# A change to a kernel

A Trainium2 kernel in raw Bass. Each change is traced through the code before it is run; then its result is given, and at the end why.

## The inputs

From the reference program:

~~~python
D_MODEL = 1024
BATCH = 1
SEQ = 256
DEPTH = 2
CHUNK = 64
SB_BLOCK = 128
EPS = 1e-6
GLA_HEADS = 4
GLA_HEAD_K = 64
GLA_HEAD_V = 128
GLA_DK = GLA_HEADS * GLA_HEAD_K
GLA_DV = GLA_HEADS * GLA_HEAD_V
GLA_GATE_RANK = 16
GLA_GATE_NORMALIZER = 16.0
SB_HEADS = 8
SB_HEAD_DIM = 64
SB_D = SB_HEADS * SB_HEAD_DIM
MIX_WIDTH = GLA_DV + SB_D
IN_WIDTH = 2 * GLA_DK + 2 * GLA_DV + GLA_GATE_RANK + 3 * SB_D
CONV_WIDTH = 31
D_FF = -(-8 * D_MODEL // (3 * 256)) * 256
N_EVEN = (DEPTH + 1) // 2
N_ODD = DEPTH // 2
DEPTH_2 = 1
RET_HEADS = 4
RET_QK_DIM = 256
RET_V_DIM = 256
RET_QK = RET_HEADS * RET_QK_DIM
RET_V = RET_HEADS * RET_V_DIM
POOL_WINDOWS = (2, 4, 8, 16)
POOL_GROUPS = 4
POOL_GROUP_DIM = 256
POOL_WIDTH = POOL_GROUPS * POOL_GROUP_DIM
N_BRANCH = 2
IN_WIDTH_2 = 2 * RET_QK + 2 * RET_V + POOL_WIDTH + N_BRANCH * D_MODEL
D_FF_2 = 2816
ROPE_BASE = 10000.0
NORM_EPS = 1e-6
FFN_RES_WEIGHT = 0.5
_drawn_inputs = setup_inputs
def setup_inputs(seed=0):
    out = dict(first_inputs(seed))
    for name, value in second_inputs(seed + 1).items():
        if name != "x":
            out[name + "_2"] = value
    return out
def setup_inputs(seed=0):
    import zlib
    import numpy as np
    out = dict(_drawn_inputs(seed))
    spreads = {}
    factors = {'hy_sb_q_norm': 4.607,
     'hy_sb_k_norm': 5.044,
     'cv_b_pw1': 5.343,
     'cv_ln_b': 5.667,
     'cv_b_pw2': 3.514,
     'norm_ffn1_2': 8.0,
     'norm_mix_2': 5.706,
     'gate_bias_2': 8.0,
     'pool_scale_2': 25.351,
     'norm_ffn2_2': 29.088,
     'norm_final_2': 8.269}
    for name, (base, spread) in spreads.items():
        noise = np.random.default_rng([zlib.crc32(name.encode()), seed]).standard_normal(out[name].shape)
        drawn = base * np.exp(spread * noise) if base else spread * noise
        out[name] = __import__('jax').numpy.asarray(drawn.astype(out[name].dtype))
    for name, factor in factors.items():
        out[name] = (out[name] * factor).astype(out[name].dtype)
    return out
~~~

## The kernel

This version passes the check below. Parts that the changes do not touch are left out, as marked.

~~~python
from contextlib import ExitStack
import concourse.bass as bass
from concourse import mybir
P = 128
D = 1024
T = 256
FC = 11
FAST = 8
UC = 2048
R = 4
S = 4
PIECES = {0: 4, 1: 2, 2: 2}
# ... lines 13 to 25 left out
class Signals:
# ... lines 27 to 36 left out
    def up(self, name, *key, by=1):
        n = self.made[name] = self.made.get(name, 0) + by
        if key:
            assert self.counting or self.value[name, key] == n
            self.value[name, key] = n
        return self.sem(name), by
    def at(self, name, *key):
        name, key = self.same.get((name, key), (name, key))
        if self.counting:
            return self.sem(name), self.value.get((name, key), 1)
        return self.sem(name), self.value[name, key]
    def last(self, name):
        return self.sem(name), self.made[name]
    def alias(self, name, key, other, other_key):
        self.same[name, key] = other, other_key
class Banks:
    def __init__(self, signals):
        self.s, self.of, self.before = signals, {}, {}
# ... lines 55 to 57 left out
    def take(self, b, *key):
        self.of[key], self.before[key] = b, self.uses[b]
        self.uses[b] += 1
        return b
# ... lines 62 to 64 left out
    def room(self, *key):
        return self.s.sem(f"empty{self.of[key]}"), self.before[key]
    def full(self, *key):
        return self.s.up(f"full{self.of[key]}", *key)
    def filled(self, *key):
        return self.s.at(f"full{self.of[key]}", *key)
    def empty(self, *key):
        name = f"empty{self.of[key]}"
        self.s.value[name, key] = self.before[key] + 1
        return self.s.sem(name), 1
# ... lines 75 to 78 left out
        self.engine, self.met = engine, {}
    def wait_ge(self, sem, value):
        if self.met.get(sem.name, 0) < value:
            self.met[sem.name] = value
            self.engine.wait_ge(sem, value)
# ... lines 84 to 88 left out
def build(nc, xin, wst, wg, wg2, cst, par, brow, cosin, rmask, pmat, dft, w_dw, b_dw, out):
    NU = wst.shape[0]
    assert NU == sum(UNITS.values())
    with ExitStack() as ctx:
        def sb(name, shape, dt=F32):
            return ctx.enter_context(nc.sbuf_tensor(name, shape, dt))
        sig = Signals(nc, ctx)
        banks = Banks(sig)
        raw = sb("raw", [P, R, UC])
        whi = sb("whi", [P, S, UC], F32R)
        wlo = sb("wlo", [P, S, UC], F32R)
# ... lines 100 to 109 left out
        AR = sb("AR", [P, 14080])
# ... lines 111 to 113 left out
        ps = [ctx.enter_context(nc.psum_tensor(f"ps{i}", [P, 512], F32)) for i in range(8)]
# ... lines 115 to 118 left out
        rstd, ss = st[:, 0:2], st[:, 2:4]
        junk = AR[:, 13056:14080]
# ... lines 121 to 138 left out
        def tcols(t):
            return slice(P * t, P * t + P)
# ... lines 141 to 149 left out
        def hi(e, q, v):
            if v < NU:
                q.wait_ge(*sig.at("raw%d" % (v % R), v))
                if v >= S:
                    q.wait_ge(*sig.at("used", v - S))
                e.copy(whi[:, v % S, :], raw[:, v % R, :]).then_inc(*sig.up("hi", v))
        def lo(e, q, v):
            if v < NU:
                q.wait_ge(*sig.at("hi", v))
                if v >= S:
                    q.wait_ge(*sig.at("used", v - S))
# ... lines 161 to 165 left out
        def hi_piece(e, q, v, n, k):
            q.wait_ge(*sig.at(f"raw{v}_{k}", v, k))
            s, cols = piece(v, n, k)
            e.copy(whi[:, s, cols], raw[:, s, cols]).then_inc(*sig.up("hi_piece", v, k))
        def lo_piece(e, q, v, n, k):
            s, cols = piece(v, n, k)
# ... lines 172 to 176 left out
        def lo_quarter(e, q, v, k, ready="hi"):
            q.wait_ge(*sig.at(ready, v))
            if v >= S:
                q.wait_ge(*sig.at("used", v - S))
            cols = slice(UC // 4 * k, UC // 4 * k + UC // 4)
            e.scalar_tensor_tensor(out=wlo[:, v % S, cols], in0=raw[:, v % R, cols], scalar=1.0,
                                   in1=whi[:, v % S, cols].bitcast(F32), op0=ALU.mult,
                                   op1=ALU.subtract).then_inc(*sig.up("lo", v) if k == 3 else sig.up("lo_quarter", v, k))
        def hi_half(e, q, v, k):
# ... lines 186 to 188 left out
            if v >= S:
                q.wait_ge(*sig.at("used", v - S))
            cols = slice(UC // 2 * k, UC // 2 * k + UC // 2)
            e.copy(whi[:, v % S, cols], raw[:, v % R, cols]).then_inc(*sig.up("hi", v) if k else sig.up("hi_half", v))
        def mm3(e, o, ah, al, bh, bl, start, stop, skip=False):
            e.matmul(o, ah, bh, start=start, stop=False, skip_group_check=skip)
            e.matmul(o, ah, bl, start=False, stop=False, skip_group_check=skip)
            return e.matmul(o, al, bh, start=False, stop=stop, skip_group_check=skip)
        def mm(e, o, a, b, start=True, stop=True, skip=False):
            return e.matmul(o, a, b, start=start, stop=stop, skip_group_check=skip)
        def tr(e, o, i):
            return e.transpose(o, i, ident[0:i.shape[0], 0:i.shape[0]])
        def h_at(stage, t, half):
            if stage is None:
                return sig.at(f"x{t}{half}", 0)
            if stage == "bp2":
                return sig.at("h_bias", t, half)
            return banks.emptied("acc", stage, t, half)
        def turn_x(e, q, name, after, t, half, src=None, to="x", ready=None):
            b = banks.take_turn(to, name, t, half)
            q.wait_ge(*banks.room(to, name, t, half))
            q.wait_ge(*(ready or h_at(after, t, half)))
# ... lines 211 to 214 left out
            last.then_inc(*banks.full(to, name, t, half))
        def quarter(e, q, key, u, t, j, b, lh, ll, ready):
            if j == 0:
                banks.take(b, key, t)
                q.wait_ge(*banks.room(key, t))
            q.wait_ge(*ready(t, j))
            for k in range(4):
                q.wait_ge(*(sig.at("lo_piece", u + j, k // 2) if u + j in PIECES else lo_at(u + j)))
                kk = 4 * j + k
                s = (u + j) % S
                last = mm3(e, ps[b][:, :], lh[:, kk, tcols(t)], ll[:, kk, tcols(t)], whi[:, s, 512 * k:512 * k + 512],
                           wlo[:, s, 512 * k:512 * k + 512], kk == 0, kk == 7)
            if j == 1:
                last.then_inc(*banks.full(key, t))
                if t == 1:
                    sig.alias("used", (u + 1,), f"full{b}", (key, t))
            elif t == 1:
                last.then_inc(*sig.up("used", u))
        def x_of(name):
            return lambda t, j: banks.emptied("x", name, t, j)
        def chunk(e, q, key, u, ready, bank=(4, 5), lh=xh, ll=xl):
            for t in range(2):
                for j in range(2):
                    quarter(e, q, key, u, t, j, bank[t], lh, ll, ready)
        def out_part(e, q, stage, u, t, k0, lh, ll, acc, first=False, last=False, high=None, low=None):
            q.wait_ge(*(sig.at("hi", u) if low else lo_at(u)))
            if first:
                for half in range(2):
                    banks.take(acc[half], "acc", stage, t, half)
                    q.wait_ge(*banks.room("acc", stage, t, half))
            parts = [(k, half, slice(1024 * k + 512 * half, 1024 * k + 512 * half + 512)) for k in range(2)
                     for half in range(2)]
            if low and first:
                for k, half, c in parts:
                    q.wait_ge(*(high if k else sig.at("first_silu", 0)))
                    mm(e, ps[acc[half]][:, :], lh[:, k0 + k, tcols(t)], whi[:, u % S, c], k == 0, False)
                for k, half, c in parts[0:2]:
                    q.wait_ge(*sig.at("lo_quarter", u, half))
                    mm(e, ps[acc[half]][:, :], lh[:, k0 + k, tcols(t)], wlo[:, u % S, c], False, False)
                q.wait_ge(*low)
                for k, half, c in parts:
                    mm(e, ps[acc[half]][:, :], ll[:, k0 + k, tcols(t)], whi[:, u % S, c], False, False)
                q.wait_ge(*lo_at(u))
                for k, half, c in parts[2:4]:
                    end = mm(e, ps[acc[half]][:, :], lh[:, k0 + k, tcols(t)], wlo[:, u % S, c], False, False)
            elif low:
                q.wait_ge(*high)
                for k, half, c in parts:
                    mm(e, ps[acc[half]][:, :], lh[:, k0 + k, tcols(t)], whi[:, u % S, c], False, False)
                q.wait_ge(*low)
                for k, half, c in parts:
                    mm(e, ps[acc[half]][:, :], ll[:, k0 + k, tcols(t)], whi[:, u % S, c], False, False)
# ... lines 267 to 278 stand in the diff
                    sig.alias("used", (u,), f"full{acc[1]}", ("acc", stage, t, 1))
            elif t == 1:
                end.then_inc(*sig.up("used", u))
        ACC = ((0, 1), (2, 3))
        def xh_at(name, t, half):
            return sig.at("first_high", 0) if (name, t, half) == ("mix0", 0, 0) else sig.at("xh", name, t, half)
        def norm_act(e, q, name, after, t, x_free=None):
            for half in range(2):
                norm_half_act(e, q, name, t, half, x_free)
            norm_square(e, q, name, after, t)
        def norm_half_act(e, q, name, t, half, x_free=None):
            q.wait_ge(*banks.filled("x", name, t, half))
            if x_free:
                q.wait_ge(*x_free)
            b = banks.of["x", name, t, half]
            for i in range(4):
                k = 4 * half + i
                last = e.activation(xh[:, k, tcols(t)], ps[b][:, 128 * i:128 * i + 128], ACT.Copy, bias=0.0,
                                    scale=parm(name, k))
            last.then_inc(*sig.up("xh", name, t, half))
        def norm_square(e, q, name, after, t):
            for half in range(2):
                q.wait_ge(*h_at(after, t, half))
            if "sumsq" in sig.made:
                q.wait_ge(*sig.last("sumsq"))
            e.activation(junk, h[:, t, :], ACT.Square, bias=0.0, scale=1.0,
                         accum_out=ss[:, t:t + 1]).then_inc(*sig.up("sumsq", name, t))
        def norm_half_dve(e, q, name, t, half):
            q.wait_ge(*xh_at(name, t, half))
            b = banks.of["x", name, t, half]
            for i in range(4):
                k = 4 * half + i
                last = e.scalar_tensor_tensor(out=xl[:, k, tcols(t)], in0=ps[b][:, 128 * i:128 * i + 128],
                                              scalar=parm(name, k), in1=xh[:, k, tcols(t)].bitcast(F32), op0=ALU.mult,
                                              op1=ALU.subtract)
            last.then_inc(*banks.empty("x", name, t, half))
        def norm_var(e, q, name, t):
            q.wait_ge(*sig.at("sumsq", name, t))
            e.tensor_scalar(rstd[:, t:t + 1], ss[:, t:t + 1], 1.0 / D, EPS, ALU.mult,
                            ALU.add).then_inc(*sig.up("var", name, t))
# ... lines 319 to 324 left out
        def norm_pool(e, q, name, t):
            q.wait_ge(*sig.at("var", name, t))
            root(e, q, rstd[:, t:t + 1], 1, "rstd", name, t)
        def residual(e, q, stage, before, t, acc, combined=None):
            q.wait_ge(*banks.filled("acc", stage, t, 1))
            for half in range(2):
                cols = slice(512 * half, 512 * half + 512)
                q.wait_ge(*(sig.at("combined", combined, t, half) if combined else h_at(before, t, half)))
                e.tensor_tensor(h[:, t, cols], ps[acc[half]][:, :], h[:, t, cols], ALU.add).then_inc(*banks.empty("acc", stage, t, half))
        def split_turned_act(e, q, to, name, t, half, dh, gain=None, y_free=None):
# ... lines 335 to 338 left out
            if gain is None:
                a = e.activation(dh[:, 4 * half:4 * half + 4, tcols(t)],
                                 ps[b][:, :].rearrange("p (k c) -> p k c", k=4), ACT.Copy, bias=0.0, scale=1.0)
            else:
                for i in range(4):
                    a = e.activation(dh[:, 4 * half + i, tcols(t)], ps[b][:, 128 * i:128 * i + 128], ACT.Copy, bias=0.0,
                                     scale=gain)
            a.then_inc(*sig.up("turned_hi", to, name, t, half))
        def split_turned_dve(e, q, to, name, t, half, dh, dl, gain=None):
            q.wait_ge(*sig.at("turned_hi", to, name, t, half))
            b = banks.of[to, name, t, half]
            if gain is None:
                at = (slice(None), slice(4 * half, 4 * half + 4), tcols(t))
                d = e.tensor_tensor(dl[at], ps[b][:, :].rearrange("p (k c) -> p k c", k=4), dh[at].bitcast(F32),
                                    ALU.subtract)
            else:
                for i in range(4):
                    at = (slice(None), 4 * half + i, tcols(t))
# ... lines 357 to 359 left out
        FF = {"ffn0": ("ff0", 1.0, "hy", "mix1", "mix0"), "ffn1": ("ff1", 1.0, "cv", "n1", "mix1"),
              "n1": ("ffa", 0.5, "ffn1", "nm", "ffn1"), "n2": ("ffb", 0.5, "ret", None, "ret")}
# ... lines 362 to 374 left out
        def tensor_hidden(e, q, f, j):
            b = banks.take(7 if 0 < j <= FAST else 6, "hid", f, j)
            q.wait_ge(*banks.room("hid", f, j))
# ... lines 378 to 381 left out
            last.then_inc(*banks.full("hid", f, j))
        def tensor_fast(e, q, f, u, j, products):
            s = u % S
            b11, t1, b21, b22 = (slice(512 * k, 512 * k + 512) for k in range(4))
            for p in products:
# ... lines 387 to 389 left out
                if j == 0:
                    banks.take(b, "fast", f, p)
                    q.wait_ge(*banks.room("fast", f, p))
# ... lines 393 to 400 left out
                if j == FAST - 1:
                    last.then_inc(*banks.full("fast", f, p))
                elif p == 6:
                    last.then_inc(*sig.up("used", u))
# ... lines 405 to 451 left out
        def scalar_gate_ffn(e, q, f, j, t):
            key = f"{f}_in{j}"
            q.wait_ge(*banks.filled(key, t))
            q.wait_ge(*sig.at("rstd", f, t))
            if j:
                q.wait_ge(*sig.at("hid", f, j - 1, t))
            e.activation(sil[:, t, :], ps[banks.of[key, t]][:, 0:256], ACT.Silu, bias=0.0,
                         scale=rstd[:, t:t + 1]).then_inc(*sig.up("sil", f, j, t))
        def scalar_hidden(e, q, f, j):
            q.wait_ge(*banks.filled("hid", f, j))
            q.wait_ge(*sig.at("used", ff_down(U[FF[f][0]], FAST - 2 if j < FAST + 2 else FAST - 1)))
            k0 = 2 * (j % 4)
            e.activation(yh[:, k0:k0 + 2, :], halves(banks.of["hid", f, j]), ACT.Copy, bias=0.0,
                         scale=1.0).then_inc(*sig.up("yh", f, j))
        def scalar_turned(e, q, f, j):
# ... lines 467 to 476 left out
            if j >= 2:
                q.wait_ge(*sig.at("used", ff_down(U[FF[f][0]], j - 2)))
# ... lines 479 to 484 left out
        def scalar_mixed(e, q, f, j):
            v = ff_down(U[FF[f][0]], j)
            q.wait_ge(*sig.at("mixed", v, 3))
            q.wait_ge(*(sig.at("used", ff_down(U[FF[f][0]], j - 1)) if j else sig.at("y_free", FF[f][4])))
            e.copy(mixh, mix).then_inc(*sig.up("mixed_hi", v))
        def scalar_ffn(e, q, f):
# ... lines 491 to 518 left out
            e.activation(fastw[0], ps[FAST_BANK[0]][:, :], ACT.Copy, bias=0.0, scale=1.0).then_inc(*banks.empty("fast", f, 0))
# ... lines 520 to 543 left out
        def vector_gate_ffn(e, q, f, j, t):
# ... lines 545 to 547 left out
            q.wait_ge(*sig.at("rstd", f, t))
            if weight != 1.0:
                scale = st[:, 92 + t:93 + t]
                if j == 0:
                    e.tensor_scalar(scale, rstd[:, t:t + 1], weight, None, ALU.mult).then_inc(*sig.up("scale", f, t))
# ... lines 553 to 560 left out
        def vector_hidden(e, q, f, j):
            k0 = 2 * (j % 4)
# ... lines 563 to 599 left out
        def vector_combine(e, q, f, steps):
            before = FF[f][2]
            c0, c1 = fastw
            def product(p):
                return ps[FAST_BANK[p]][:, :]
            def part(t, half):
                q.wait_ge(*h_at(before, t, half))
                q.wait_ge(*banks.filled("x", f, t, half))
                q.wait_ge(*sig.at("sumsq", f, t))
                return h[:, t, 512 * half:512 * half + 512]
            for step in steps:
                if step == 0:
                    q.wait_ge(*banks.filled("fast", f, 1))
                    o = part(0, 0)
                    e.tensor_tensor(o, product(1), o, ALU.add).then_inc(*banks.empty("fast", f, 1))
                if step == 1:
# ... lines 616 to 618 left out
                    e.tensor_tensor(o, o, c0, ALU.add).then_inc(*sig.up("combined", f, 0, 0))
                    q.wait_ge(*sig.at("combined", f, 0, 0))
                    q.wait_ge(*banks.filled("fast", f, 5))
                    e.tensor_tensor(c0, product(5), c0, ALU.add).then_inc(*banks.empty("fast", f, 5))
                    q.wait_ge(*banks.emptied("fast", f, 5))
                    q.wait_ge(*banks.filled("fast", f, 6))
                    e.tensor_tensor(c1, product(6), c0, ALU.add).then_inc(*banks.empty("fast", f, 6))
                if step == 2:
                    q.wait_ge(*banks.emptied("fast", f, 6))
                    q.wait_ge(*banks.filled("fast", f, 4))
                    e.tensor_tensor(c0, product(4), c0, ALU.add).then_inc(*sig.up("v"))
                    o = part(1, 0)
                    e.tensor_tensor(o, o, c1, ALU.add).then_inc(*sig.up("v"))
                    o = part(1, 1)
                    e.tensor_tensor(o, o, c1, ALU.add).then_inc(*sig.up("v"))
                    q.wait_ge(*sig.last("v"))
                    o = part(0, 1)
                    e.tensor_tensor(o, o, c0, ALU.add).then_inc(*sig.up("v"))
# ... lines 637 to 641 left out
                    e.tensor_tensor(o, product(4), o, ALU.add).then_inc(*banks.empty("fast", f, 4))
# ... lines 643 to 646 left out
                    e.tensor_tensor(o, product(2), o, ALU.add).then_inc(*banks.empty("fast", f, 2))
# ... lines 648 to 716 left out
        def gpsimd_ffn(e, q, f):
# ... lines 718 to 720 left out
            for j in range(FAST):
# ... lines 722 to 725 left out
                e.tensor_tensor(s1, a21, a22, ALU.add).then_inc(*sig.up("sum1", f, j))
# ... lines 727 to 757 left out
        def tensor_heads(e, q, name, t):
            b = banks.take_turn("turned", name, t)
            q.wait_ge(*banks.room("turned", name, t))
# ... lines 761 to 763 left out
            last.then_inc(*banks.full("turned", name, t))
        def scalar_heads(e, q, name, t):
            q.wait_ge(*banks.filled(name, t))
            q.wait_ge(*sig.at("rstd", "mix0", t))
            if name == "sk":
                q.wait_ge(*sig.at("heads", "sq", t))
            e.activation(sqn[:, t, :], ps[banks.of[name, t]][:, :], ACT.Copy, bias=0.0,
                         scale=rstd[:, t:t + 1]).then_inc(*banks.empty(name, t))
        def vector_heads(e, q, name, t):
# ... lines 773 to 777 left out
            e.tensor_reduce(s8, tp.rearrange("p (h d) -> p h d", h=8), AXX, ALU.add).then_inc(*sig.up("v"))
            q.wait_ge(*sig.last("v"))
            e.tensor_scalar(s8, s8, 1.0 / 64, EPS, ALU.mult, ALU.add).then_inc(*sig.up("heads_var", name, t))
# ... lines 781 to 796 left out
        def scalar_plain(e, q, name, t):
            q.wait_ge(*banks.filled(name, t))
            e.activation(PLAIN[name][:, t, :], ps[4 + t][:, :], ACT.Copy, bias=0.0,
                         scale=rstd[:, t:t + 1]).then_inc(*banks.empty(name, t))
        def tensor_gate_rank(e, q):
            b = banks.take_turn("glT")
            q.wait_ge(*banks.room("glT"))
# ... lines 804 to 814 left out
            last.then_inc(*banks.full("glT"))
        def scalar_gate_rank(e, q):
            q.wait_ge(*banks.filled("glT"))
            q.wait_ge(*sig.last("sumsq"))
            e.activation(glT, ps[banks.of["glT",]][:, 0:256], ACT.Copy, bias=0.0, scale=1.0).then_inc(*banks.empty("glT"))
        def tensor_gate_log(e, q):
            b = banks.take_turn("gate_log")
            q.wait_ge(*banks.room("gate_log"))
# ... lines 823 to 826 left out
            last.then_inc(*banks.full("gate_log"))
        def vector_gate_log(e, q):
# ... lines 829 to 831 left out
            for t in range(2):
                q.wait_ge(*sig.at("rstd", "mix0", t))
# ... lines 834 to 836 left out
        def scalar_gate_log(e, q):
# ... lines 838 to 840 left out
            e.activation(e1, la2, ACT.Abs, bias=0.0, scale=1.0).then_inc(*sig.up("a"))
            q.wait_ge(*sig.last("a"))
            e.activation(e1, e1, ACT.Exp, bias=0.0, scale=-1.0).then_inc(*sig.up("a"))
            q.wait_ge(*sig.last("a"))
            e.activation(e1, e1, ACT.Ln, bias=1.0, scale=1.0).then_inc(*sig.up("gate_ln", 0))
# ... lines 846 to 849 left out
        def tensor_decays(e, q):
            b = banks.take_turn("rest")
            q.wait_ge(*banks.room("rest"))
# ... lines 853 to 855 left out
            last.then_inc(*banks.full("rest"))
            b = banks.take_turn("decay")
            q.wait_ge(*banks.room("decay"))
# ... lines 859 to 862 left out
            last.then_inc(*banks.full("decay"))
        def scalar_decays(e, q):
            q.wait_ge(*banks.filled("rest"))
            q.wait_ge(*sig.at("log_a", 0))
            e.activation(e1, ps[banks.of["rest",]][:, :], ACT.Exp, bias=0.0, scale=1.0 / 16).then_inc(*banks.empty("rest"))
# ... lines 868 to 872 left out
        def tensor_z_scores(e, q, pair):
            heads = (2 * pair, 2 * pair + 1)
            for i in heads:
                banks.take(i % 2, "z", i)
                q.wait_ge(*banks.room("z", i))
# ... lines 878 to 880 left out
            for s0, t0 in ((0, 0), (128, 128)):
                for i in heads:
                    rows = slice(64 * (i % 2), 64 * (i % 2) + 64)
                    last = mm(e, ps[i % 2][:, t0 + s0:t0 + s0 + 256 - t0], skT[rows, pair, s0:s0 + 128], sqT[rows, pair, t0:256])
                    if s0:
                        last.then_inc(*banks.full("z", i))
        def scalar_z_scores(e, q, i):
# ... lines 888 to 893 left out
            e.activation(w, ps[i % 2][:, 0:384], ACT.Abs, bias=0.0, scale=1.0).then_inc(*sig.up("a"))
            q.wait_ge(*sig.last("a"))
            e.activation(w, w, ACT.Exp, bias=0.0, scale=-1.0).then_inc(*sig.up("a"))
            q.wait_ge(*sig.last("a"))
            e.activation(w, w, ACT.Ln, bias=1.0, scale=1.0).then_inc(*sig.up("z_ln", i))
# ... lines 899 to 921 left out
        def tensor_z_between(e, q, i):
            bt = ps[i % 2]
            banks.take(i % 2, "between", i)
            q.wait_ge(*banks.room("between", i))
# ... lines 926 to 931 left out
            last.then_inc(*banks.full("between", i))
        def vector_z_between(e, q, i):
            ls, kp, w = zbufs[i % 2]
            q.wait_ge(*banks.filled("between", i))
            e.tensor_tensor(w, ls, ps[i % 2][:, 0:384], ALU.add).then_inc(*banks.empty("between", i))
        def scalar_z_between(e, q, i):
            w = zbufs[i % 2][2]
            q.wait_ge(*banks.emptied("between", i))
            e.activation(w, w, ACT.Exp, bias=0.0, scale=1.0).then_inc(*sig.up("z_exp", i))
# ... lines 941 to 944 left out
        def tensor_z_values(e, q, pair):
            heads = (2 * pair, 2 * pair + 1)
            bk, c0 = 2 + pair // 2, 256 * (pair % 2)
            if pair % 2 == 0:
                banks.take(bk, "sb", pair // 2)
                q.wait_ge(*banks.room("sb", pair // 2))
# ... lines 951 to 959 left out
            last.then_inc(*(banks.full("sb", pair // 2) if pair % 2 else sig.up("z_read", pair)))
# ... lines 961 to 969 left out
        def tensor_turn_q(e, q):
            b = banks.take_turn("gqT")
            q.wait_ge(*banks.room("gqT"))
# ... lines 973 to 978 left out
            last.then_inc(*banks.full("gqT"))
# ... lines 980 to 989 left out
        def tensor_state(e, q, t):
            bank = [banks.take_turn("update", 2 * t + c) for c in range(2)]
            for c in range(2):
                q.wait_ge(*banks.room("update", 2 * t + c))
# ... lines 994 to 1106 left out
            tensor_low(e, q, 1, 0, (2, 3)).then_inc(*sig.up("used", 0))
# ... lines 1108 to 1486 left out
        def freq_at(c, m):
            if c == 0:
                b, c0, group = (6, 7, 3)[m], 0, m
            else:
                b, c0, group = (None, (6, 7), (4, 5))[c][m // 2], 256 * (m % 2), m // 2
            return b, c0, group
        def tensor_forward(e, q, c):
            at, n = CH[c]
            for t in range(2):
                for j in range(at // 256, (at + n) // 256):
                    q.wait_ge(*sig.at("u_lo", j, t))
                for m in range(3):
                    b, c0, group = freq_at(c, m)
                    first = m == 0 or freq_at(c, m - 1)[2] != group
# ... lines 1501 to 1509 left out
        def tensor_last_forward(e, q, t, ms):
# ... lines 1511 to 1513 left out
            for m in ms:
                b, c0, group = freq_at(2, m)
                first = m == 0 or freq_at(2, m - 1)[2] != group
# ... lines 1517 to 1524 left out
            for m in ms:
                b, c0, group = freq_at(2, m)
# ... lines 1527 to 1584 left out
        def scalar_freq(e, q, c, parts=(0, 1, 2)):
# ... lines 1586 to 1596 left out
        def vector_freq(e, q, c, parts=(0, 1, 2)):
# ... lines 1598 to 1613 left out
        def vector_stats(e, q, t, part):
            c = max(0, part - 1)
            b, c0 = conv_bank(t, c), 256 if part == 1 else 0
            q.wait_ge(*banks.filled("conv", t, c))
            e.bn_stats(bn[:, t, 6 * part:6 * part + 6], ps[b][:, c0:c0 + 256]).then_inc(*sig.up("bn", t, part))
        def vector_moments(e, q, t):
            for part in range(4):
                q.wait_ge(*sig.at("bn", t, part))
            e.bn_aggr(mv[:, 2 * t:2 * t + 2], bn[:, t, :]).then_inc(*sig.up("v"))
            q.wait_ge(*sig.last("v"))
            e.tensor_scalar(mv[:, 2 * t + 1:2 * t + 2], mv[:, 2 * t + 1:2 * t + 2], EPS, None,
                            ALU.add).then_inc(*sig.up("ln_var", t))
# ... lines 1626 to 1634 left out
        def scalar_normed(e, q, t, c):
# ... lines 1636 to 1638 left out
            for part in range(4):
                q.wait_ge(*sig.at("bn", t, part))
            e.activation(xn[:, t, at:at + n], ps[conv_bank(t, c)][:, 0:n], ACT.Identity, bias=st[:, 88 + t:89 + t],
                         scale=mv[:, 2 * t + 1:2 * t + 2]).then_inc(*banks.empty("conv", t, c))
        def tensor_normed(e, q, t, half):
            b = (4, 6)[t] + half
            banks.take(b, "normed", t, half)
            q.wait_ge(*banks.room("normed", t, half))
# ... lines 1647 to 1651 left out
            last.then_inc(*banks.full("normed", t, half))
        def scalar_silu(e, q, t, c):
# ... lines 1654 to 1657 left out
            if (t, c) == (0, 1):
                for g in range(2):
                    q.wait_ge(*banks.filled("freq", 2, g))
                for k in (0, 1):
                    d = e.activation(yh[:, k, tcols(0)], ps[b][:, P * k:P * k + P], ACT.Silu, scale=parm("ln_g", k),
                                     bias=parm("ln_b", k))
                    d.then_inc(*(sig.up("act_hi", 0, 1) if k else sig.up("first_silu", 0)))
                for k in (0, 1):
                    d = e.activation(act[:, k, tcols(0)], ps[b][:, P * k:P * k + P], ACT.Silu, scale=parm("ln_g", k),
                                     bias=parm("ln_b", k))
# ... lines 1668 to 1687 left out
        def tensor_conv(e, q):
            x = x_of("mix1")
            for j in range(4):
                u = U["pw1"] + 2 * j
                for t in range(2):
                    banks.take(4 + t, "pw1", j, t)
                    for i in range(2):
                        if i == 0:
                            q.wait_ge(*banks.room("pw1", j, t))
# ... lines 1697 to 1703 left out
                        if i == 1:
                            last.then_inc(*banks.full("pw1", j, t))
                        elif t == 1:
                            last.then_inc(*sig.up("used", u))
# ... lines 1708 to 1852 left out
        def gpsimd_conv(e, q):
            norm_pool(e, q, "mix1", 1)
            q.wait_ge(*sig.at("ld_bp2", 0))
            for t in range(2):
                for half in range(2):
                    cols = slice(512 * half, 512 * half + 512)
                    q.wait_ge(*h_at("ffn0", t, half))
                    q.wait_ge(*banks.emptied("x", "mix1", t, half))
                    q.wait_ge(*sig.at("sumsq", "mix1", t))
                    e.tensor_tensor(h[:, t, cols], h[:, t, cols], bp2[:, cols], ALU.add).then_inc(*sig.up("h_bias", t, half))
# ... lines 1863 to 1884 left out
        def tensor_pooled(e, q, g):
            b = banks.take_turn("pooled", g)
            q.wait_ge(*banks.room("pooled", g))
# ... lines 1888 to 1890 left out
            for c in (2 * g, 2 * g + 1):
                o = 256 * (c % 2)
                cols = slice(P * c, P * c + P)
                mm(e, ps[b][:, o:o + 256], vn[:, 0, cols], pm[:, g, 0:256], start=c % 2 == 0, stop=False, skip=True)
                last = mm(e, ps[b][:, o + 128:o + 256], vn[:, 1, cols], pm[:, g, 256:384], start=False, stop=True, skip=True)
            last.then_inc(*banks.full("pooled", g))
# ... lines 1897 to 1905 left out
        def scalar_copied(e, q, key, j, t):
            q.wait_ge(*banks.filled(key, t))
            q.wait_ge(*sig.at("rstd", "nm", t))
            if key in ("v0", "v1"):
                q.wait_ge(*banks.filled("pooled", 3))
            e.activation(vn[:, t, 512 * j:512 * j + 512], ps[banks.of[key, t]][:, :], ACT.Copy, bias=0.0,
                         scale=rstd[:, t:t + 1]).then_inc(*banks.empty(key, t))
        def vector_gate(e, q, which, j, t):
# ... lines 1914 to 1916 left out
            q.wait_ge(*sig.at("rstd", "nm", t))
# ... lines 1918 to 1920 left out
            e.scalar_tensor_tensor(out=dst[:, t, 512 * j:512 * j + 512], in0=ps[4 + t][:, :], scalar=rstd[:, t:t + 1],
                                   in1=gb[:, 1024 * which + 512 * j:1024 * which + 512 * j + 512], op0=ALU.mult,
                                   op1=ALU.add).then_inc(*banks.empty(key, t))
        def scalar_gate(e, q, which, j, t):
            g = (merged if which else sig0)[:, t, 512 * j:512 * j + 512]
            q.wait_ge(*banks.emptied(f"g{which}{j}", t))
            e.activation(g, g, ACT.Sigmoid, bias=0.0, scale=1.0).then_inc(*sig.up("gate_sig", which, j, t))
# ... lines 1928 to 1932 left out
        def vector_merge(e, q, j, t):
# ... lines 1934 to 1939 left out
            e.tensor_tensor(m, m, s, ALU.add).then_inc(*sig.up("merged", j, t))
# ... lines 1941 to 1955 left out
        def vector_rotary(e, q, key, before, t):
# ... lines 1957 to 1964 left out
            q.wait_ge(*sig.at("rstd", "nm", t))
# ... lines 1966 to 1978 left out
            e.tensor_tensor(o[:, :, 1, :], o[:, :, 1, :], w, ALU.add).then_inc(*sig.up("rotated", key, t))
        def tensor_rotary_turn(e, q, key, t):
            b = banks.take_turn("rot", key, t)
            q.wait_ge(*banks.room("rot", key, t))
# ... lines 1983 to 1985 left out
            last.then_inc(*banks.full("rot", key, t))
# ... lines 1987 to 1993 left out
        def tensor_ret_scores(e, q, i):
            hh, b = 2 * (i % 2), i % 2
            banks.take(b, "sc", i)
            q.wait_ge(*banks.room("sc", i))
# ... lines 1998 to 2004 left out
            last.then_inc(*banks.full("sc", i))
# ... lines 2006 to 2013 left out
        def tensor_ret_values(e, q, i):
            vc = slice(256 * i, 256 * i + 256)
            s, c0 = sc[i % 2], 256 * (i % 2)
            if i % 2 == 0:
                for t in range(2):
                    banks.take(2 + t, "pv", t, i // 2)
                    q.wait_ge(*banks.room("pv", t, i // 2))
# ... lines 2021 to 2024 left out
            mm(e, ps[3][:, c0:c0 + 256], s[:, 256:384], vn[:, 1, vc], start=False,
               stop=True).then_inc(*(banks.full("pv", 1, i // 2) if i % 2 else sig.up("pv", i)))
# ... lines 2027 to 2033 left out
        def vector_ret_norm(e, q, j):
            for t in range(2):
# ... lines 2036 to 2042 left out
                e.tensor_reduce(s2, r.rearrange("p (h d) -> p h d", h=2), AXX, ALU.add).then_inc(*sig.up("v"))
                q.wait_ge(*sig.last("v"))
                e.tensor_scalar(s2, s2, 1.0 / 256, EPS, ALU.mult, ALU.add).then_inc(*sig.up("ret_var", j, t))
# ... lines 2046 to 2051 left out
        def scalar_ret_gate(e, q, j, t):
# ... lines 2053 to 2056 left out
            e.activation(gt, ps[4 + t][:, :], ACT.Silu, bias=0.0, scale=rstd[:, t:t + 1]).then_inc(*banks.empty(f"gr{j}", t))
# ... lines 2058 to 2062 left out
        def tensor_ret(e, q):
# ... lines 2064 to 2086 left out
            for g in range(4):
                banks.take(g, "pw", g)
                q.wait_ge(*banks.room("pw", g))
# ... lines 2090 to 2095 left out
                last.then_inc(*banks.full("pw", g))
# ... lines 2097 to 2109 left out
            tensor_rotary_turn(e, q, "k0", 0)
            quarter(e, q, "q1", RU["q1"], 0, 0, 4, xh, xl, x)
            quarter(e, q, "q1", RU["q1"], 0, 1, 4, xh, xl, x)
            tensor_rotary_turn(e, q, "k0", 1)
# ... lines 2114 to 2246 left out
        def vector_ret(e, q):
# ... lines 2248 to 2273 left out
            for key, before in (("q0", None), ("k0", "q0")):
# ... lines 2275 to 2277 left out
            vector_rotary(e, q, "q1", "k0", 0)
# ... lines 2279 to 2281 left out
            vector_rotary(e, q, "q1", "k0", 1)
# ... lines 2283 to 2312 left out
            vector_merge(e, q, 1, 0)
            split_turned_dve(e, q, "x", "merge", 0, 0, xh, xl)
            lo(e, q, RU["ru1"] + 4)
            split_turned_dve(e, q, "x", "merge", 1, 0, xh, xl)
            vector_merge(e, q, 1, 1)
            lo(e, q, RU["ru1"] + 5)
            for t in range(2):
                split_turned_dve(e, q, "x", "merge", t, 1, xh, xl)
            lo(e, q, RU["out"] + 4)
            lo(e, q, RU["out"] + 5)
            residual(e, q, "ret", "n1", 0, RACC[0])
            norm_dve(e, q, "n2", 0)
            residual(e, q, "ret", "n1", 1, RACC[1])
            lo(e, q, RU["out"] + 6)
        def gpsimd_ret(e, q):
            norm_pool(e, q, "nm", 1)
            gpsimd_ret_norm(e, q, 0)
# ... lines 2330 to 2336 stand in the diff
            norm_square(e, q, "out", "n2", 0)
# ... lines 2338 to 2375 stand in the diff
            def load_x(t, half):
                load(h[:, t, 512 * half:512 * half + 512], xin[t][half], f"x{t}{half}")
            def load_piece(v, n, k):
                s, cols = piece(v, n, k)
                src = wst[v][P // n * k:P // n * k + P // n, :].rearrange("a (b c) -> (a b) c", b=n)
                e.dma_start(raw[:, v, cols], src).then_inc(*sig.up(f"raw{v}_{k}", v, k, by=16))
            load_x(0, 0)
            load(pr[:, :], par, "ld_par")
            load_piece(0, 4, 0)
            load_piece(0, 4, 1)
            load_x(1, 0)
            load_piece(0, 4, 2)
            load_piece(0, 4, 3)
            load_x(0, 1)
            load_x(1, 1)
            load_piece(1, 2, 0)
            load_piece(1, 2, 1)
# ... lines 2393 to 2399 left out
            for v in range(R, NU):
# ... lines 2401 to 2406 left out
                if v == U["ff0"] + 31:
                    q.wait_ge(*sig.at("used", ff_down(U["ff0"], FAST - 1)))
                    load(bp1, brow["b_pw1"], "ld_bp1")
                if v == U["pw1"] + 2:
                    for t in range(2):
                        for half in range(2):
                            q.wait_ge(*sig.at("combined", "ffn0", t, half))
                    load(bp2, brow["b_pw2"], "ld_bp2")
                if v == R0 + 4:
                    q.wait_ge(*sig.at("used", ff_down(U["ffa"], FAST - 1)))
                    load(gb, brow["gate_bias"], "ld_gb")
                    load(cosn.rearrange("p a b c -> p (a b c)"), cosin, "ld_cs")
                    load(rm.rearrange("p a b -> p (a b)"), rmask, "ld_rm")
                    load(pm.rearrange("p a b -> p (a b)"), pmat, "ld_pm")
                q.wait_ge(*lo_at(v - R))
                load(raw[:, v % R, :], wst[v], "raw%d" % (v % R), v)
            q.wait_ge(*sig.at("used", ff_down(U["ffb"], FAST - 1)))
# ... lines 2424 to 2433 stand in the diff
            tensor_conv(e, q)
            tensor_ffn(e, q, "ffn1")
            tensor_ffn(e, q, "n1")
            tensor_ret(e, q)
            tensor_ffn(e, q, "n2")
        def scalar_program(e, q):
            scalar_hybrid(e, q)
            scalar_ffn(e, q, "ffn0")
            scalar_conv(e, q)
            scalar_ffn(e, q, "ffn1")
            scalar_ffn(e, q, "n1")
            scalar_ret(e, q)
            scalar_ffn(e, q, "n2")
            scalar_out(e, q)
        def vector_program(e, q):
            vector_hybrid(e, q)
            vector_ffn(e, q, "ffn0")
# ... lines 2451 to 2454 left out
            vector_ffn(e, q, "n2")
            vector_out(e, q)
        def gpsimd_program(e, q):
# ... lines 2458 to 2463 left out
            gpsimd_ffn(e, q, "n2")
# ... lines 2465 to 2496 left out
    half = 128
# ... lines 2498 to 2545 left out
def layout(i):
# ... lines 2547 to 2583 left out
    def cols(x):
# ... lines 2585 to 2624 left out
~~~

## The check

Each version is built for the chip and then run in the instruction-level simulator with its race detector on. The run must end, and the outputs must be finite and agree with the reference within bounds. A version can fail by a data race, a semaphore race, a deadlock, NaN or inf, wrong values, a read of memory that it has not written, or a refusal by the build. The simulator fills memory that was never written with NaN and refuses most reads of bytes that still belong to an earlier tile.

## Change 1, to the kernel above

~~~diff
--- before.py
+++ after.py
@@ -267,12 +267,22 @@
                 q.wait_ge(*lo_at(u))
                 for k, half, c in parts:
                     end = mm(e, ps[acc[half]][:, :], lh[:, k0 + k, tcols(t)], wlo[:, u % S, c], False, False)
+            elif last and stage == "n2" and t == 1:
+                banks.take(4, "acc", stage, t, 2)
+                q.wait_ge(*banks.room("acc", stage, t, 2))
+                for part, b, at, n in ((0, ps[acc[0]], 0, 512), (1, ps[acc[1]], 512, 256), (2, ps[4], 768, 256)):
+                    for k in range(2):
+                        c = slice(1024 * k + at, 1024 * k + at + n)
+                        end = mm3(e, b[:, 0:n], lh[:, k0 + k, tcols(t)], ll[:, k0 + k, tcols(t)],
+                                  whi[:, u % S, c], wlo[:, u % S, c], part == 2 and k == 0, k == 1, skip=part == 1)
+                    end.then_inc(*banks.full("acc", stage, t, part))
+                sig.alias("used", (u,), "full4", ("acc", stage, t, 2))
+                return
             else:
-                for k, half, c in (sorted(parts, key=lambda x: x[1]) if last and stage == "n2" and t == 1 else parts):
+                for k, half, c in parts:
                     end = mm3(e, ps[acc[half]][:, :], lh[:, k0 + k, tcols(t)], ll[:, k0 + k, tcols(t)],
-                              whi[:, u % S, c], wlo[:, u % S, c], first and k == 0, last and k == 1)
-                    if (last and stage == "n2") and t == 1 and k == 1 and half == 0:
-                        end.then_inc(*banks.full("acc", stage, t, 0))
+                              whi[:, u % S, c], wlo[:, u % S, c], first and k == 0, last and k == 1,
+                              skip=(stage, t, half) == ("n2", 1, 1))
             if last:
                 end.then_inc(*banks.full("acc", stage, t, 1))
                 if t == 1:
@@ -2330,7 +2340,6 @@
             gpsimd_ret_norm(e, q, 1)
             norm_pool(e, q, "n2", 0)
         ms = st[:, 84:86]
-        LEFT = 640
         fin = ar(0, 1024)
         res = ar(1024, 2, D)
         def scalar_out(e, q):
@@ -2338,38 +2347,47 @@
             q.wait_ge(*sig.at("rstd", "out", 0))
             q.wait_ge(*sig.at("gained_first", 0))
             e.activation(res[:, 0, :], res[:, 0, :], ACT.Copy, bias=0.0, scale=rstd[:, 0:1]).then_inc(*sig.up("out", 0))
-            for half in range(2):
-                q.wait_ge(*h_at("n2", 1, half))
-                q.wait_ge(*(sig.at("sumsq", "out", 0) if half == 0 else sig.at("mean_half", 0)))
-                e.activation(junk[:, 512 * half:512 * half + 512], h[:, 1, 512 * half:512 * half + 512], ACT.Square, bias=0.0,
-                             scale=1.0 / 32, accum_out=ms[:, half:half + 1]).then_inc(*sig.up("mean_half", half))
+            q.wait_ge(*sig.at("sumsq", "out", 0))
+            q.wait_ge(*h_at("n2", 1, 0))
+            q.wait_ge(*h_at("n2", 1, 1))
+            e.activation(junk[:, 0:768], h[:, 1, 0:768], ACT.Square, bias=0.0,
+                         scale=1.0 / 32, accum_out=ms[:, 0:1]).then_inc(*sig.up("mean_part", 0))
+            q.wait_ge(*h_at("n2", 1, 2))
+            e.activation(junk[:, 768:1024], h[:, 1, 768:1024], ACT.Square, bias=0.0,
+                         scale=1.0 / 32, accum_out=ms[:, 1:2]).then_inc(*sig.up("mean_part", 1))
             q.wait_ge(*sig.at("rstd", "out", 1))
             q.wait_ge(*sig.at("gained", 1, 1))
-            e.activation(res[:, 1, LEFT:D], res[:, 1, LEFT:D], ACT.Copy, bias=0.0,
-                         scale=rstd[:, 1:2]).then_inc(*sig.up("out_right", 1))
-            q.wait_ge(*sig.at("out_right", 1))
-            e.dma_start(out[1][:, LEFT:D], res[:, 1, LEFT:D]).then_inc(*sig.up("stored_right", 1, by=16))
+            e.activation(res[:, 1, 0:512], res[:, 1, 0:512], ACT.Copy, bias=0.0,
+                         scale=rstd[:, 1:2]).then_inc(*sig.up("out_left", 1))
+            q.wait_ge(*sig.at("out_left", 1))
+            e.dma_start(out[1][:, 0:512], res[:, 1, 0:512]).then_inc(*sig.up("stored_left", 1, by=16))
         def vector_out(e, q):
             q.wait_ge(*sig.at("ld_fin", 0))
             for half in range(2):
                 q.wait_ge(*h_at("n2", 0, half))
             e.tensor_tensor(res[:, 0, :], h[:, 0, :], fin, ALU.mult).then_inc(*sig.up("gained_first", 0))
             norm_var(e, q, "out", 0)
-            for half in range(2):
-                cols = slice(512 * half, 512 * half + 512)
-                q.wait_ge(*banks.filled("acc", "n2", 1, half))
-                q.wait_ge(*sig.at("combined", "n2", 1, half))
-                e.tensor_tensor(h[:, 1, cols], ps[ACC[1][half]][:, :], h[:, 1, cols],
-                                ALU.add).then_inc(*banks.empty("acc", "n2", 1, half))
-                q.wait_ge(*h_at("n2", 1, half))
-                e.tensor_tensor(res[:, 1, cols], h[:, 1, cols], fin[:, cols], ALU.mult).then_inc(*sig.up("gained", 1, half))
-            for half in range(2):
-                q.wait_ge(*sig.at("mean_half", half))
+            q.wait_ge(*banks.filled("acc", "n2", 1, 0))
+            q.wait_ge(*sig.at("combined", "n2", 1, 0))
+            e.tensor_tensor(h[:, 1, 0:512], ps[ACC[1][0]][:, :], h[:, 1, 0:512], ALU.add).then_inc(*banks.empty("acc", "n2", 1, 0))
+            q.wait_ge(*banks.filled("acc", "n2", 1, 1))
+            q.wait_ge(*sig.at("combined", "n2", 1, 1))
+            e.tensor_tensor(h[:, 1, 512:1024], ps[ACC[1][1]][:, :], h[:, 1, 512:1024],
+                            ALU.add).then_inc(*banks.empty("acc", "n2", 1, 1))
+            q.wait_ge(*banks.filled("acc", "n2", 1, 2))
+            q.wait_ge(*h_at("n2", 1, 1))
+            e.tensor_tensor(h[:, 1, 768:1024], ps[4][:, 0:256], h[:, 1, 768:1024],
+                            ALU.add).then_inc(*banks.empty("acc", "n2", 1, 2))
+            q.wait_ge(*h_at("n2", 1, 0))
+            e.tensor_tensor(res[:, 1, 0:512], h[:, 1, 0:512], fin[:, 0:512], ALU.mult).then_inc(*sig.up("gained", 1, 1))
+            for part in range(2):
+                q.wait_ge(*sig.at("mean_part", part))
             q.wait_ge(*sig.at("rstd", "n2", 1))
             e.tensor_scalar(rstd[:, 1:2], ms[:, 0:1], ms[:, 1:2], EPS, ALU.add, ALU.add).then_inc(*sig.up("var", "out", 1))
             q.wait_ge(*sig.at("rstd", "out", 1))
-            q.wait_ge(*sig.at("gained", 1, 1))
-            e.tensor_scalar(res[:, 1, 0:LEFT], res[:, 1, 0:LEFT], rstd[:, 1:2], None, ALU.mult).then_inc(*sig.up("out_left", 1))
+            q.wait_ge(*h_at("n2", 1, 2))
+            e.scalar_tensor_tensor(out=res[:, 1, 512:1024], in0=h[:, 1, 512:1024], scalar=rstd[:, 1:2], in1=fin[:, 512:1024],
+                                   op0=ALU.mult, op1=ALU.mult).then_inc(*sig.up("out_right", 1))
         def sync_program(e, q):
             def load(dst, src, name, key=0):
                 e.dma_start(dst, src).then_inc(*sig.up(name, key, by=16))
@@ -2424,10 +2442,10 @@
             load(fin, brow["norm_final"], "ld_fin")
             q.wait_ge(*sig.at("out", 0))
             e.dma_start(out[0], res[:, 0, :]).then_inc(*sig.up("stored", 0, by=16))
-            q.wait_ge(*sig.at("out_left", 1))
-            e.dma_start(out[1][:, 0:LEFT], res[:, 1, 0:LEFT]).then_inc(*sig.up("stored", 1, by=16))
+            q.wait_ge(*sig.at("out_right", 1))
+            e.dma_start(out[1][:, 512:D], res[:, 1, 512:D]).then_inc(*sig.up("stored", 1, by=16))
             q.wait_ge(*sig.at("stored", 1))
-            q.wait_ge(*sig.at("stored_right", 1))
+            q.wait_ge(*sig.at("stored_left", 1))
         def tensor_program(e, q):
             tensor_hybrid(e, q)
             tensor_ffn(e, q, "ffn0")
~~~

### Trace

1. The hunks.
- Hunk 1 (`out_part`): a new branch for `last and stage == "n2" and t == 1`. It takes bank 4 as key `("acc","n2",1,2)`, runs three parts into `ps[2][:, 0:512]`, `ps[3][:, 0:256]`, `ps[4][:, 0:256]`, raises `full2`, `full3`, `full4`, aliases `used` to `full4`. The `else` branch gains `skip` for `("n2", 1, 1)`.
- Hunk 2: `LEFT` goes.
- Hunk 3 (`scalar_out`, `vector_out`): squares over 0:768 and 768:1024 into `junk` and `ms`, signal `mean_part`; three adds into `h[:, 1, :]`; `res[:, 1, :]` split at 512; signals `gained`, `out_left`, `out_right`, `stored_left`.
- Hunk 4 (sync): store of `out[1][:, 512:D]`, final wait on `stored_left`.

2. Columns of the new branch. `ACC[1] = (2, 3)`. Part 0: `c` = 0:512 (k=0), 1024:1536 (k=1). Part 1: 512:768, 1536:1792. Part 2: 768:1024, 1792:2048. All lie inside `UC = 2048`, and together they cover the old `parts`. Output columns 768:1024 of this last unit go to `ps[4][:, 0:256]`; the earlier units' sums for those columns stay in `ps[3][:, 256:512]`. The branch follows `elif low:`; the callers' arguments are left out.

3. Accumulation flags. `part == 2 and k == 0` sets start only on the first matmul into bank 4. The Trainium skill, "PSUM — Partial Sum Buffer", states that such a matmul clears the written-bits of its own 2 KiB bank only, and that later matmuls add where the bit is set. Banks 2 and 3 keep their bits, so parts 0 and 1 add to the running sums. In bank 4 the first matmul overwrites 0:256 and five more add. The page's warning about two open groups in one bank needs a second start; bank 3 has one, `first and k == 0`. Stop falls on k=1 of each part. In bank 3 the closing matmul covers 0:256 of a group opened on 0:512, and every matmul of that group now carries `skip_group_check`: `skip=part == 1` here, `skip=(stage, t, half) == ("n2", 1, 1)` in `else`. The `low` branches call `mm` without skip; which stages pass `low` is left out, and the printed wait on `first_silu` belongs to the convolution stage.

4. Is bank 4 free? `banks.take(4, ...)` records `before = uses[4]` = n, and `room` waits `empty4 >= n`. Its printed previous use could be `"fast"` product banks (`FAST_BANK` is left out), released through `banks.empty("fast", f, ...)` in `vector_combine`. If product 4's or 2's release is awaited, `vector_combine` needs `filled("fast", ...)`, `emptied("fast", ...)`, `h_at(before, ...)`, `filled("x", ...)`, `sumsq`, `combined` and `last("v")`; none names the last `acc` part, so no cycle appears. After the take, `full4` and `empty4` each rise once more: `banks.full(..., 2)` and `banks.empty("acc","n2",1,2)`, the latter to value n+1.

5. Signals of the branch. `banks.full("acc", stage, t, part)` looks up `of[key]`: 2 and 3 from the `first` call, 4 from the new take. Each is raised once, on the last matmul of its part, as before for 0 and 1; the `return` skips the second `full` of line 277. One matmul carries one increment. Matmuls complete in program order (same page), so `full4` implies all three parts read `whi`, `wlo`, `lh`, `ll`; the alias of `used` points at that last increment.

6. Bank collisions while the tensor engine still writes. Vector reads `ps[2]` after `filled(...,0)`, while parts 1 and 2 write banks 3 and 4. It reads all of `ps[3]` after `filled(...,1)`, when only bank 4 is written. It reads `ps[4][:, 0:256]` after `filled(...,2)`; exactly those columns were written. Is `ps[3][:, 256:512]` written? The `first` unit writes `ps[acc[half]][:, :]` in full. Each add has one PSUM input.

7. The adds into `h[:, 1, :]`. Add 0 writes 0:512 after `combined("n2",1,0)`; add 1 writes 512:1024 after `combined("n2",1,1)`. Add 2 reads and writes 768:1024, which add 1 wrote on the same engine; the Trainium skill, "VectorE: DVE Perf Modes", warns that this needs a semaphore. `q.wait_ge(*h_at("n2", 1, 1))` supplies it, being `banks.emptied("acc","n2",1,1)`, raised by add 1. Sum for 768:1024: h + earlier units + last unit, complete.

8. Scalar's reads of `h`. Square A reads 0:768 after `h_at("n2",1,0)` and `h_at("n2",1,1)`. Add 2 may run alongside, on 768:1024, disjoint columns. Square B reads 768:1024 after `h_at("n2",1,2)`. `ms[:,0] + ms[:,1]` = Σ(h/32)² over 1024 columns = mean, since 32² = 1024.

9. `junk` writes. `norm_square("out", 0)` writes all of `junk`. A waits `sumsq("out",0)`; B writes 768:1024 with no wait of its own, but the same queue passed that wait before A. A and B are disjoint. The removed wait on `mean_half 0` ordered the two accumulating activations; does B depend on A? They write different `ms` columns and different `junk` ranges, and vector waits for both `mean_part` values, 1 and 2. The Trainium skill lists the scalar queue as strict FIFO, so A raises the semaphore first. No shared bytes remain between them.

10. `res[:, 1, 0:512]`. Vector writes it after `h_at("n2",1,0)` and raises `gained(1,1)`, now value 1, the only increment. Scalar waits `rstd("out",1)` and `gained(1,1)`, scales in place, waits `out_left`, then issues the DMA. `res[:, 1, 512:1024]`: one `scalar_tensor_tensor`, (h × rstd) × fin, after `rstd("out",1)` and `h_at("n2",1,2)`; columns 512:768 come from add 1, whose wait the queue passed in step 7. All operands are SBUF at partition 0. `ld_fin` was awaited at the top. Earlier users of the `res` region: the first write now comes later than before, after `filled(...,2)`, so every wait that preceded the old write still precedes it.

11. `rstd[:, 1:2]`. The var write still waits `rstd("n2",1)` and both squares. `var("out",1)` feeds the pool's root (lines left out), both readers wait for it. Cycle check: squares need adds 0 to 2, which precede the `mean_part` waits on vector; scalar's earlier wait `gained_first` is raised before them. No loop.

12. Stores. `out[0]`, `out[1][:, 512:D]` after `out_right`, `out[1][:, 0:512]` from scalar: all columns, no overlap. `stored` reaches 32 for key 1, the full count of its two DMAs; `stored_left` waits 16. `LEFT`, `mean_half`, `stored_right` have no printed user left.

13. Weighing. No fault follows from the printed lines. The riskiest new access is add 2 on `h[:, 1, 768:1024]` from the freshly taken bank 4: `banks.room("acc", stage, t, 2)` closes the write, `filled("acc","n2",1,2)` and `h_at("n2", 1, 1)` close the reads. What stays open is the partial stop in bank 3, covered by the skip flags, and the unseen bank-4 history. The version is expected to pass.

Verdict before the run: it passes the check (chance of passing: 85 in 100).

### Result

The version passed the check. It also gave the right result on a Trainium2 chip.

## Why change 1 passed

A near version failed with a data race:

~~~text
PsumBankConflict: PSUM bank conflict (core 0): DVE READ(ps3) and the earlier PE WRITE(ps3) both use PSUM bank 3, partitions 0-31, and nothing orders them: the earlier instruction is PE instruction #5445 and engine DVE is only synchronized with PE instructions through #5439.
Prior Instruction I-6694 :  PE Matmult out=[dt.float32@ps3_set+256:[[512, 128], [1, 256]]] in=[dt.float32r@whi_set+1792:[[8192, 128], [1, 256]], dt.float32r@yl_set+1408:[[2048, 128], [1, 128]]] start_tensor_calc=False stop_tensor_calc=True tile_size=(128, 128) tile_position=(0, 0)  update:S[full3]++1
[cut]
~~~

From that version to this one (the hunks that bear on the fault; 2 others are left out):

~~~diff
--- before.py
+++ after.py
@@ -269,19 +269,19 @@
                     end = mm(e, ps[acc[half]][:, :], lh[:, k0 + k, tcols(t)], wlo[:, u % S, c], False, False)
             elif last and stage == "n2" and t == 1:
-                for at, n in ((0, 512), (512, 256), (768, 256)):
-                    b, c0 = ps[acc[at // 512]], at % 512
+                banks.take(4, "acc", stage, t, 2)
+                q.wait_ge(*banks.room("acc", stage, t, 2))
+                for part, b, at, n in ((0, ps[acc[0]], 0, 512), (1, ps[acc[1]], 512, 256), (2, ps[4], 768, 256)):
                     for k in range(2):
                         c = slice(1024 * k + at, 1024 * k + at + n)
-                        end = mm3(e, b[:, c0:c0 + n], lh[:, k0 + k, tcols(t)], ll[:, k0 + k, tcols(t)],
-                                  whi[:, u % S, c], wlo[:, u % S, c], False, k == 1, skip=True)
-                    if at == 0:
-                        end.then_inc(*banks.full("acc", stage, t, 0))
-                    elif at == 512:
-                        end.then_inc(*sig.up("third_quarter", 0))
+                        end = mm3(e, b[:, 0:n], lh[:, k0 + k, tcols(t)], ll[:, k0 + k, tcols(t)],
+                                  whi[:, u % S, c], wlo[:, u % S, c], part == 2 and k == 0, k == 1, skip=part == 1)
+                    end.then_inc(*banks.full("acc", stage, t, part))
+                sig.alias("used", (u,), "full4", ("acc", stage, t, 2))
+                return
             else:
                 for k, half, c in parts:
                     end = mm3(e, ps[acc[half]][:, :], lh[:, k0 + k, tcols(t)], ll[:, k0 + k, tcols(t)],
                               whi[:, u % S, c], wlo[:, u % S, c], first and k == 0, last and k == 1,
-                              skip=stage == "n2" and t == 1)
+                              skip=(stage, t, half) == ("n2", 1, 1))
             if last:
                 end.then_inc(*banks.full("acc", stage, t, 1))
@@ -2371,14 +2371,14 @@
             q.wait_ge(*sig.at("combined", "n2", 1, 0))
             e.tensor_tensor(h[:, 1, 0:512], ps[ACC[1][0]][:, :], h[:, 1, 0:512], ALU.add).then_inc(*banks.empty("acc", "n2", 1, 0))
-            q.wait_ge(*sig.at("third_quarter", 0))
+            q.wait_ge(*banks.filled("acc", "n2", 1, 1))
             q.wait_ge(*sig.at("combined", "n2", 1, 1))
-            e.tensor_tensor(h[:, 1, 512:768], ps[ACC[1][1]][:, 0:256], h[:, 1, 512:768],
-                            ALU.add).then_inc(*sig.up("third_added", 0))
+            e.tensor_tensor(h[:, 1, 512:1024], ps[ACC[1][1]][:, :], h[:, 1, 512:1024],
+                            ALU.add).then_inc(*banks.empty("acc", "n2", 1, 1))
+            q.wait_ge(*banks.filled("acc", "n2", 1, 2))
+            q.wait_ge(*h_at("n2", 1, 1))
+            e.tensor_tensor(h[:, 1, 768:1024], ps[4][:, 0:256], h[:, 1, 768:1024],
+                            ALU.add).then_inc(*banks.empty("acc", "n2", 1, 2))
             q.wait_ge(*h_at("n2", 1, 0))
-            e.tensor_tensor(res[:, 1, 0:256], h[:, 1, 0:256], fin[:, 0:256], ALU.mult).then_inc(*sig.up("gained", 1, 0))
-            q.wait_ge(*banks.filled("acc", "n2", 1, 1))
-            e.tensor_tensor(h[:, 1, 768:1024], ps[ACC[1][1]][:, 256:512], h[:, 1, 768:1024],
-                            ALU.add).then_inc(*banks.empty("acc", "n2", 1, 1))
-            e.tensor_tensor(res[:, 1, 256:512], h[:, 1, 256:512], fin[:, 256:512], ALU.mult).then_inc(*sig.up("gained", 1, 1))
+            e.tensor_tensor(res[:, 1, 0:512], h[:, 1, 0:512], fin[:, 0:512], ALU.mult).then_inc(*sig.up("gained", 1, 1))
             for part in range(2):
                 q.wait_ge(*sig.at("mean_part", part))
~~~

The tightest place is PSUM bank 3, which the vector engine reads while the tensor engine is still finishing the last unit. The deciding rule is in the Trainium skill, "PSUM — Partial Sum Buffer": two engines on one bank and quadrant at once collide, even on disjoint columns.

In the near version all three parts stayed in the `acc` banks. Of the tensor engine's signals for bank 3, vector waited only on `third_quarter`, then read `ps[ACC[1][1]][:, 0:256]`, while the part at 768 wrote columns 256:512 of the same bank. The message names that write: I-6694, `ps3_set+256`, weights at `whi_set+1792`, `update:S[full3]++1`, PE #5445. DVE was synchronized through #5439, six matmuls earlier, which is one part (two k, three matmuls each). The reader's instruction is cut, but that add is the only printed vector read of bank 3 that comes after the wait on `third_quarter` and before the wait on `full3`.

Here the third part is `(2, ps[4], 768, 256)`, so part 1 is the last writer of bank 3 and raises `full3`. `q.wait_ge(*banks.filled("acc", "n2", 1, 1))` puts the read of bank 3 after it, while TensorE writes only bank 4. `banks.room("acc", stage, t, 2)` guards that bank, `part == 2 and k == 0` starts it, and `h_at("n2", 1, 1)` orders the second add into 768:1024. The kernel before the change was protected by raising `full3` only after its last write. The near version on a chip: not run.

The trace in hindsight. Step 6 decided it: bank 3 is read after `filled(...,1)`, "when only bank 4 is written", the ordering the near version lacked. Step 7 closed the add on 768:1024; step 4 checked the wait for bank 4 but left that bank's earlier uses open. Steps 2, 3, 4 and 11 rested on left-out lines: the callers' arguments, which stages pass `low`, `FAST_BANK`, the pool's root. The run settles both open doubts: the partial stop in bank 3 was accepted with the skip flags, and the wait for bank 4 formed no cycle. The right result on the chip supports the sums of steps 3 and 7.

To carry over. When the last accumulation unit is split so that part of the result can be read early, check for each early read that no later matmul writes the same PSUM bank and quadrant without waiting for that read, whatever the columns, and that the awaited signal covers the last matmul into the bank before the read, as one on that matmul or on a later matmul does.
